# A change to a kernel

A Trainium2 kernel in raw Bass. Each change is traced through the code before it is run; then its result is given, and at the end why.

## The inputs

From the reference program:

~~~python
D_MODEL = 1024
BATCH = 1
SEQ = 1024
DEPTH = 2
N_MEM = 256
D_MAIN = D_MODEL
N_POOL_GROUPS = 4
POOL_WINDOWS = (2, 4, 8, 16)
POOL_GROUP = D_MAIN // N_POOL_GROUPS
FOX_HEADS = 16
FOX_HEAD_DIM = D_MAIN // FOX_HEADS
MEM_HEADS = 4
MEM_HEAD_DIM = 128
D_MEM = MEM_HEADS * MEM_HEAD_DIM
D_MIX = D_MAIN + D_MEM
D_IN = 2 * D_MIX
N_A = DEPTH // 2
N_B = DEPTH - N_A
Q_BLOCK = 128
ALPHA = (2 * DEPTH) ** 0.25
BETA = (8 * DEPTH) ** -0.25
LN_EPS = 1e-5
DEPTH_2 = 1
MIX_WIDTH = D_MODEL
GMLP_WIDTH = MIX_WIDTH // 2
RWKV_WIDTH = MIX_WIDTH - GMLP_WIDTH
HEAD_DIM = 64
GMLP_HEADS = GMLP_WIDTH // HEAD_DIM
RWKV_HEADS = RWKV_WIDTH // HEAD_DIM
CHUNK = 128
DECAY_LORA = 32
ICLR_LORA = 32
GATE_LORA = 96
RWKV_PROJ = 3 * RWKV_WIDTH + DECAY_LORA + ICLR_LORA + GATE_LORA
IN_WIDTH = 2 * GMLP_WIDTH + RWKV_PROJ
N_GROUPS = 4
EXPERTS_PER_GROUP = 8
N_EXPERTS = N_GROUPS * EXPERTS_PER_GROUP
TOP_K = 2
EXPERT_HIDDEN = 512
MOE_BLOCK = 128
RMS_EPS = 1e-6
GN_EPS = 64e-5
def setup_inputs(seed=0):
    out = dict(first_inputs(seed))
    for name, value in second_inputs(seed + 1).items():
        if name != "x":
            out[name + "_2"] = value
    return out
def setup_inputs(seed=0):
    import zlib
    import numpy as np
    out = dict(_drawn_inputs(seed))
    spreads = {}
    factors = {'mem': 2.888,
     'w_mem_kv': 2.747,
     'pool_scale': 3.359,
     'ada_b_2': 4.137,
     'norm1_g_2': 3.245,
     'gmlp_ln_w_2': 8.0,
     'gmlp_ln_b_2': 8.0,
     'gmlp_bs_2': 3.234,
     'rwkv_w2_2': 8.0,
     'rwkv_k_k_2': 21.809,
     'rwkv_k_a_2': 4.827,
     'rwkv_gn_w_2': 8.0,
     'rwkv_gn_b_2': 39.903,
     'norm2_g_2': 3.248,
     'router_group_b_2': 8.0,
     'router_expert_b_2': 25.15}
    for name, (base, spread) in spreads.items():
        noise = np.random.default_rng([zlib.crc32(name.encode()), seed]).standard_normal(out[name].shape)
        drawn = base * np.exp(spread * noise) if base else spread * noise
        out[name] = __import__('jax').numpy.asarray(drawn.astype(out[name].dtype))
    for name, factor in factors.items():
        out[name] = (out[name] * factor).astype(out[name].dtype)
    return out
~~~

## The kernel

This version passes the check below. Parts that the changes do not touch are left out, as marked.

~~~python
import math
from contextlib import ExitStack
import concourse.bass as bass
from concourse import mybir
F32 = mybir.dt.float32
F32R = mybir.dt.float32r
BF16 = mybir.dt.bfloat16
I32 = mybir.dt.int32
U32 = mybir.dt.uint32
ALU = mybir.AluOpType
ACT = mybir.ActivationFunctionType
X = mybir.AxisListType.X
P = 128
D = 1024
S = 1024
NT = S // P
ND = D // P
HALF = 512
NH = S // HALF
# ... lines 20 to 27 left out
MEM_SCALE = 128.0 ** -0.5
# ... lines 29 to 37 left out
        self.banks, self.full, self.free = banks, full, free
        self.n, self.at = 0, {}
    def take(self, key):
        self.at[key] = self.n
        self.n += 1
        before = self.n - len(self.banks)
        return self.banks[self.at[key] % len(self.banks)], (before if before > 0 else None)
    def next(self):
        before = self.n + 1 - len(self.banks)
        return self.banks[self.n % len(self.banks)], (before if before > 0 else None)
    def nth(self, key):
        return self.at[key] + 1
    def bank(self, key):
        return self.banks[self.at[key] % len(self.banks)]
class Chain:
    def __init__(self, sem):
        self.sem, self.n = sem, 0
# ... lines 55 to 62 left out
    def sem(self, name):
        if self.of_stage is None:
            return self.ctx.enter_context(self.nc.semaphore(name))
        self.of_stage.append(self.nc.alloc_semaphore(name=name))
        return self.of_stage[-1]
# ... lines 68 to 79 left out
    bank, free = ring.next()
# ... lines 81 to 85 left out
        self.nc, self.E = nc, E
# ... lines 87 to 91 left out
        E = self.E
# ... lines 93 to 97 left out
        self.nc, self.E, self.used = nc, E, used
# ... lines 99 to 117 left out
        E, cols = self.E, slice(hf * HALF, (hf + 1) * HALF)
# ... lines 119 to 209 left out
def stage_memory_kv(nc, E, A):
    with ExitStack() as st:
        halves, landed = E.kv_w, E.kv_landed
# ... lines 213 to 257 left out
class MemoryAttention:
    def __init__(self, nc, E, layer, ringA, ringD, st):
        self.nc, self.E, self.ringA, self.ringD = nc, E, ringA, ringD
# ... lines 261 to 264 left out
        self.bias = E.sb("mem_bias" + n, [P, NT], ctx=st)
# ... lines 266 to 293 left out
        for hf in range(NH):
# ... lines 295 to 320 left out
        for hf in range(NH):
# ... lines 322 to 324 left out
    def exps(self, act, h):
        nc, ring = self.nc, self.ringA
        for tp in range(NT // 2):
# ... lines 328 to 330 left out
            for j in range(2):
                t = 2 * tp + j
                last = nc.scalar.activation(self.probs[:, t, :], ring.bank(("s", h, tp))[:, j * N_MEM:(j + 1) * N_MEM], ACT.Exp,
                                            bias=self.bias[:, t:t + 1], scale=MEM_SCALE, accum_out=self.total[:, t:t + 1])
# ... lines 335 to 352 left out
        ringA = Ring(E.banks[0:4], E.sem("l0A_full"), E.sem("l0A_free"))
        ringD = Ring(E.banks[4:8], E.sem("l0D_full"), E.sem("l0D_free"))
# ... lines 355 to 486 left out
class NormTurn:
    def __init__(self, nc, E, name, ring, st, rows_set, to, scale, shift):
        self.nc, self.E, self.ring, self.rows_set, self.to, self.scale, self.shift = nc, E, ring, rows_set, to, scale, shift
        self.rows = [E.sb(f"{name}_rows{i}", [P, D], ctx=st) for i in range(2)]
        self.ssq, self.dev, self.inv = (E.sb(f"{name}_{x}", [P, 2], ctx=st) for x in ("ssq", "dev", "inv"))
        self.sq_set, self.dev_set, self.xn_set = (E.sem(f"{name}_{x}") for x in ("sq_set", "dev_set", "xn_set"))
        self.stored = None
# ... lines 494 to 517 left out
    def evacuate(self, act, t, halves=(0, 1)):
        nc, ring = self.nc, self.ring
        for h in halves:
            act.wait_ge(ring.full, ring.nth(("t", t, h)))
            for k in range(4):
                c = 4 * h + k
                last = nc.scalar.activation(self.to[:, c, t * P:(t + 1) * P], ring.bank(("t", t, h))[:, k * P:(k + 1) * P], ACT.Identity,
                                            bias=self.shift[:, c:c + 1], scale=self.scale[:, c:c + 1])
            last.then_inc(ring.free, 1)
def stage_out(nc, E, A, layer, rows_in, rows_out, modulate=False, whole=NY):
    n = f"{layer}"
    with ExitStack() as st:
# ... lines 530 to 541 left out
        shift = E.sb("ln_shift" + n, [P, D], ctx=st)
# ... lines 543 to 546 left out
        NX = 2 if SPLIT else 3
        xs = [E.sb(f"x_tile{n}_{i}", [P, D], ctx=st) for i in range(NX)]
        x_landed = [E.sem(f"x_tile_landed{n}_{i}") for i in range(NX)]
        stored = [E.sem(f"x_stored{n}_{i}") for i in range(NX)]
        ln_landed, x_hi_set, whole_used = E.sem("ln_landed" + n), E.sem("out_x_hi_set" + n), E.sem("whole_used" + n)
        var_set, dev_set, rows_set = E.sem("var_set" + n), E.sem("dev_set" + n), E.sem("rows_set" + n)
        ringD = Ring(E.banks[0:4], E.sem("outD_full" + n), E.sem("outD_free" + n))
        ringA = Ring(E.banks[4:8], E.sem("outA_full" + n), E.sem("outA_free" + n))
        norm = NormTurn(nc, E, "n1", ringA, st, rows_set, E.xT, E.mod[:, ND:2 * ND], E.mod[:, 0:ND]) if modulate else None
        with nc.Block() as block:
            @block.tensor
            def _(pe):
# ... lines 559 to 569 left out
                for t in range(NT):
                    banks = []
# ... lines 572 to 702 left out
class Forget:
    def __init__(self, nc, E, A, ring, room, st):
        self.nc, self.E, self.A, self.ring = nc, E, A, ring
# ... lines 706 to 709 left out
        self.landed, self.stored = E.sem("wf_landed"), E.sem("cum_stored")
# ... lines 711 to 724 left out
        nc, E = self.nc, self.E
        pe.wait_ge(self.set["split"], 1)
        for hf in range(NH):
# ... lines 728 to 734 left out
    def softplus(self, act):
        nc, e, of = self.nc, self.e, self.set
# ... lines 737 to 741 left out
        nc.scalar.activation(e, e, ACT.Ln, bias=self.E.ones[0:FOX_HEADS, 0:1]).then_inc(of["log"], 1)
    def biased(self, dve, link):
        V, ring, of = self.nc.vector, self.ring, self.set
        link(dve, V.memset(self.one, 1.0))
        for hf in range(NH):
# ... lines 747 to 751 left out
    def sums(self, dve, link):
        V, of = self.nc.vector, self.set
# ... lines 754 to 757 left out
def stage_fox(nc, E, A):
# ... lines 759 to 761 left out
    with ExitStack() as st:
# ... lines 763 to 774 left out
        top, bias, total, inv = (E.sb("fox_" + x, [P, 2], ctx=st) for x in ("top", "bias", "total", "inv"))
# ... lines 776 to 1066 left out
        ringA = Ring(E.banks[0:4], E.sem("mA_full"), E.sem("mA_free"))
        ringD = Ring(E.banks[4:8], E.sem("mD_full"), E.sem("mD_free"))
# ... lines 1069 to 1249 left out
RW = 512
HD = 64
NPAIR = RW // P
C = 64
NC = S // C
LORA, GATE_LORA = 32, 96
DECAY = math.exp(-0.5)
LEVELS = 5
UNITS = 4
# ... lines 1259 to 1266 left out
        self.nc, self.E, self.A, self.ring = nc, E, A, ring
# ... lines 1268 to 1273 left out
        self.rows = [E.sb(f"gate_rows{i}", [P, HALF], ctx=st) for i in range(2)]
        self.small, self.stored = E.sem("ada_small"), E.sem("gates_stored")
# ... lines 1276 to 1279 left out
        for to, src in ((self.c_cols[:], A["c_2_cols"]), (self.b[:], A["ada_b_2_cols"]),
                        (gain[:, 0:ND], A["norm1_g_2_cols"]), (gain[:, ND:2 * ND], A["norm2_g_2_cols"])):
# ... lines 1282 to 1284 left out
        for hf in range(2):
# ... lines 1286 to 1294 left out
        for hf in range(2):
# ... lines 1296 to 1302 left out
        V, to = self.nc.vector, self.sum[g % self.SUMS][:]
# ... lines 1304 to 1321 left out
        nc, E, part = self.nc, self.E, self.sum[g % self.SUMS]
        bank, free = self.ring.take(("ada", g))
# ... lines 1324 to 1331 left out
    def take(self, dve, link, g):
        V, E, ring = self.nc.vector, self.E, self.ring
        dve.wait_ge(ring.full, ring.nth(("ada", g)))
        bank = ring.bank(("ada", g))
        if g in self.GATES:
            i, hf = self.GATES.index(g) // 2, g % 2
            dve.wait_ge(self.b_landed[hf], 16 * (i + 1))
            link(dve, V.tensor_tensor(self.rows[hf][:], bank[:], self.rows[hf][:], ALU.add))
            dve.sem_inc(ring.free, 1)
            dve.sem_inc(self.rows_set, 1)
        else:
            V.tensor_tensor(E.mod[:, 4 * g:4 * g + 4], bank[:, 0:4], self.b[:, 4 * g:4 * g + 4], ALU.add).then_inc(ring.free, 1)
    def gains(self, dve, link):
        V, E, ring = self.nc.vector, self.E, self.ring
# ... lines 1346 to 1349 left out
def stage_rwkv_pairs(nc, E, A):
    with ExitStack() as st:
# ... lines 1352 to 1357 left out
        cols = E.sb("rwkv_cols", [P, 12 + 4 * 6], ctx=st)
        mu, w0c, a0c, kkc, kac, rkc = (cols[:, 0:12], *(cols[:, 12 + 4 * i:16 + 4 * i] for i in range(5)))
# ... lines 1360 to 1363 left out
        of_w, of_a = slice(0, LORA), slice(LORA, 2 * LORA)
# ... lines 1365 to 1367 left out
        lw, cl, e2, tmp = (E.sb(x, [P, S], ctx=st) for x in ("lw", "cl", "e2", "tmp"))
        headsel = E.sb("headsel", [P, 2], ctx=st)
        m_up = E.sb("m_up", [P, C], ctx=st)
        m_upeq = E.sb("m_upeq", [P, C], ctx=st)
        m_low0 = E.sb("m_low0", [P, C], ctx=st)
        m_level = E.sb("m_level", [P, LEVELS + 1, C], ctx=st)
        full = E.sb("m_full", [P, P], ctx=st)
        masks_set = E.sem("masks_set")
        r = [E.sb(f"r{i}", [P, S], ctx=st) for i in range(2)]
        k, v, at, bt, rate = (E.sb(x, [P, S], ctx=st) for x in ("k", "v", "at", "bt", "rate"))
        ctr = E.sb("ctr", [P, NC], ctx=st)
        tok = {x: E.sb("tok_" + x, [P, NT, P], ctx=st) for x in "bkv"}
        W = NT * C
        abT, akT, rbT, rkT, Xm, XT, T1 = (E.sb(x, [P, 2, W], ctx=st) for x in ("abT", "akT", "rbT", "rkT", "Xm", "XT", "LX"))
        L = E.sb("L", [P, LEVELS, 2, W], ctx=st)
        aAV, GH = (E.sb(x, [P, 2, NT, 2 * HD], ctx=st) for x in ("aAV", "GH"))
        flat = lambda m: L[:, m - 1, :, :].rearrange("p j n -> p (j n)")
        MTs, Ns, QTs = flat(2), flat(3), flat(4)
        Yi = flat(5).rearrange("p (t n) -> p t n", t=NT)
        ringA = Ring(E.banks[0:4], E.sem("rwA_full"), E.sem("rwA_free"))
        ringD = Ring(E.banks[4:8], E.sem("rwD_full"), E.sem("rwD_free"))
        w_uv = E.sb("w_uv", [P, ND, UVW], ctx=st)
# ... lines 1390 to 1396 stand in the diff
        fill = {("small", 0): 1, ("first", 0): 3}
        for c in range(NPAIR):
            fill |= {("X", c): 1, ("ak", c): 1, ("GH", c): 1, ("N", c): 1}
            if c > 0:
                fill |= {("level", c, 3): 1, ("level", c, 4): 1}
                fill |= {("Yi", c): 2} if c == NPAIR - 1 else {("rk", c): 1, ("level", c, 2): 1}
        units = [(q, t) for q in range(2 * GW // UVW) for t in range(NT)]
        assert sum(fill.values()) == len(units)
        script = [("lora",)]
        front = [("proj", "r"), ("proj", "k"), ("proj", "v"), ("small",), ("sums",)]
        first_front = front[0:2] + front[3:5] + front[2:3]
# ... lines 1408 to 1412 left out
        for c in range(NPAIR):
# ... lines 1414 to 1416 left out
            for m in range(1, LEVELS + 1):
                script.append(("level", c, m))
                script.append(("fill", "level", c, m))
                if c + 1 < NPAIR:
                    f = front[m - 1]
                    script.append((f[0], c + 1, *f[1:]))
# ... lines 1423 to 1428 stand in the diff
                def take(ring, key):
                    bank, free = ring.take(key)
                    wait(pe, ring.free, free)
                    return bank
                def lora():
                    pe.wait_ge(E.w_lora_landed, 16)
                    for i, (lo, n) in enumerate(LORAS):
                        for hf in range(NH):
                            bank = take(ringA, ("lora", i, hf))
# ... lines 1438 to 1441 left out
                def proj(c, kind):
                    m = 3 * c + KIND.index(kind)
                    pe.wait_ge(w_landed[m % NW], 16 * (m // NW + 1))
                    for hf in range(NH):
# ... lines 1446 to 1448 left out
                                                    start=(d == 0), stop=(d == ND - 1))
                        last.then_inc(ringA.full, 1)
                def small_(c):
# ... lines 1452 to 1460 stand in the diff
                    if c == 0:
                        pe.wait_ge(masks_set, E.n_masks)
                    pe.wait_ge(S_["sq"], c + 1)
                    for hf in range(NH):
                        bank = take(ringA, ("n", c, hf))
                        nc.tensor.matmul(bank[:], blocksum[:], tmp[:, hf * HALF:(hf + 1) * HALF], start=True, stop=True).then_inc(ringA.full, 1)
                def turn(c):
                    for x, src in (("v", v), ("k", k), ("b", bt), ("a", at)):
                        if x == "v":
                            pe.wait_ge(S_["shift"], 3 * c + 3)
                        if x == "k":
                            pe.wait_ge(S_["front"], c + 1)
                        for hf in range(NH):
# ... lines 1474 to 1493 left out
                def a_part(c):
                    aT, bT, kT, rT = at, bt, k, r[c % 2]
                    for name, left, right in (("ab", bT, aT), ("X", aT, bT), ("ak", kT, aT), ("rb", bT, rT), ("rk", kT, rT)):
                        banks = [take(ringD, (name, c, j)) for j in range(2)]
                        for t, rows in chunks:
# ... lines 1499 to 1505 stand in the diff
                def level(c, m):
                    for j in range(2):
                        pe.wait_ge(S_["level"], 2 * (LEVELS * c + m - 1) + j + 1)
# ... lines 1509 to 1526 stand in the diff
                    for j in range(2):
                        bank = take(ringA, ("AV", c, j))
                        pe.wait_ge(ringD.free, ringD.nth(("ak", c, j)))
                        for t, rows in chunks:
                            last = nc.tensor.matmul(bank[rows, of(t)], akT[rows, j, of(t)], tok["v"][rows, t, j * HD:(j + 1) * HD], start=True, stop=True)
                        last.then_inc(ringA.full, 1)
                def tail(c):
                    for j in range(2):
                        pe.wait_ge(ringA.free, ringA.nth(("AV", c, j)))
                        pe.wait_ge(ringD.free, ringD.nth(("dXT", c, LEVELS, j)))
                        if j == 1:
                            fill_("GH", c)
                        for th in range(2):
                            bank = take(ringA, ("GH", c, j, th))
                            for t, rows in chunks[8 * th:8 * th + 8]:
                                u = t % UNITS
# ... lines 1543 to 1580 stand in the diff
                         "fill": fill_}
                for name, *args in script:
                    steps[name](*args)
                keep_warm(nc, E, pe, ringA, 10)
            @block.sync
            def _(sp):
                n = 0
                for to, src in ((wa2[of_w, :], A["rwkv_w2_2"][0]), (wa2[of_a, :], A["rwkv_a2_2"][0]),
                                (mu, A["mu_main_cols"]), (mu_x[0][of_w, :], A["mu_w_col"]), (mu_x[0][of_a, :], A["mu_a_col"]), (mu_x[1][:], A["mu_g_col"]),
                                (w0c, A["rwkv_w0_2_cols"]), (a0c, A["rwkv_a0_2_cols"]), (kkc, A["rwkv_k_k_2_cols"]),
# ... lines 1591 to 1664 left out
            def _(pool):
# ... lines 1666 to 1691 left out
                for m in range(0, LEVELS + 1):
# ... lines 1693 to 1698 left out
                    diagonal(m_level[:, m, :])
                done(nc.gpsimd.memset(restart[:], 1.0))
                keep(restart[:].rearrange("p (b n) -> p b n", n=C), [[0, NC], [1, C]], ALU.is_gt, 0, 0)
                done(nc.gpsimd.memset(headsel[:], 1.0))
                keep(headsel[:, 0:1], [[0, 1]], ALU.is_ge, HD - 1, -1)
                keep(headsel[:, 1:2], [[0, 1]], ALU.is_ge, -HD, 1)
                pool.sem_inc(masks_set, E.n_masks)
                for c in range(NPAIR):
# ... lines 1707 to 1713 stand in the diff
                                    pool.wait_ge(S_["stored"], 64 * c)
                            nc.gpsimd.tensor_tensor(L[:, m - 1, j, :].rearrange("p (t n) -> p t n", t=NT), abT[:, j, :].rearrange("p (t n) -> p t n", t=NT),
                                                    m_level[:, m:m + 1, :].broadcast_to([P, NT, C]), ALU.mult).then_inc(S_["level"], 1)
            @block.scalar
            def _(act):
# ... lines 1719 to 1721 left out
                def lora():
                    for i, (_, n) in enumerate(LORAS):
                        for hf in range(NH):
                            bank = got(("lora", i, hf))
                            if i > 0 and hf == 0:
                                act.wait_ge(S_["lora"], i)
                            nc.scalar.copy(z[0:n, 1 + hf * HALF:1 + (hf + 1) * HALF], bank[0:n, :]).then_inc(ringA.free, 1)
                    act.wait_ge(S_["lora"], 1)
                    nc.scalar.activation(xwa[of_w, :], xwa[of_w, :], ACT.Tanh).then_inc(S_["tanh"], 1)
                    act.wait_ge(S_["lora"], 2)
                    nc.scalar.activation(E.xg[:], E.xg[:], ACT.Sigmoid)
                def proj(c, kind):
                    m = 3 * c + KIND.index(kind)
                    for hf in range(NH):
                        bank = got((kind, c, hf))
                        if hf == 0 and m > 0:
# ... lines 1738 to 1745 stand in the diff
                                    act.wait_ge(S_["front"], c)
                                else:
                                    act.wait_ge(ringA.full, ringA.nth(("bonus", c - 1)))
                            nc.scalar.activation(to[:, hf * HALF:(hf + 1) * HALF], bank[:], ACT.Sigmoid, bias=bias[:, c:c + 1]).then_inc(ringA.free, 1)
                    act.wait_ge(S_["shift"], 3 * c + 2)
                    if c > 0:
                        act.wait_ge(S_["front"], c)
                    nc.scalar.activation(tmp[:], k[:], ACT.Square, scale=kkc[:, c:c + 1]).then_inc(S_["sq"], 1)
                def sums(c):
                    for hf in range(NH):
# ... lines 1756 to 1759 left out
                    act.wait_ge(S_["cc"], c + 1)
                    nc.scalar.activation(e2[:], cl[:], ACT.Exp, scale=-1.0).then_inc(S_["exp1"], 1)
                    nc.scalar.activation(cl[:], cl[:], ACT.Exp).then_inc(S_["exp2"], 1)
                    nc.scalar.activation(E.carry[:, c, :], E.carry[:, c, :], ACT.Exp)
                    nc.scalar.activation(lw[:], lw[:], ACT.Exp).then_inc(S_["exp3"], 1)
                def turn(c):
                    for x in "vkba":
                        for hf in range(NH):
                            bank = got(("t" + x, c, hf))
                            if x == "v" and hf == 0 and c > 0:
                                act.wait_ge(S_["rstore"], 16 * c)
                            if x == "a":
                                if hf == 0 and c > 0:
                                    act.wait_ge(ringA.full, ringA.nth(("GH", c - 1, 1, 1)))
                                to = aAV[:, :, 4 * hf:4 * hf + 4, 0:HD].rearrange("p j t n -> p t j n")
                                nc.scalar.copy(to, bank.rearrange("p (t j n) -> p t j n", t=4, j=2)).then_inc(ringA.free, 1)
                            else:
                                nc.scalar.copy(tok[x][:, 4 * hf:4 * hf + 4, :], bank.rearrange("p (t n) -> p t n", t=4)).then_inc(ringA.free, 1)
                    bank = got(("bonus", c))
                    nc.scalar.copy(E.bonus[:, :, 2 * c:2 * c + 2], bank[:, 0:2 * NT].rearrange("p (t j) -> p t j", t=NT)).then_inc(ringA.free, 1)
                turns = iter(units)
                def fill_(*at_):
                    for _ in range(fill.get(at_, 0)):
                        q, t = next(turns)
                        n = q * NT + t
                        bank = got(("uv", q, t))
                        if n >= 2:
# ... lines 1787 to 1792 stand in the diff
                    for j in range(2):
                        bank = got(("AV", c, j))
                        nc.scalar.copy(aAV[:, j, :, HD:2 * HD], bank.rearrange("p (t n) -> p t n", t=NT)).then_inc(ringA.free, 1)
                def level(c, m):
                    for j in range(2):
                        bank = got(("T1", c, m, j))
                        if not (c == 0 and m == 1):
                            before = (c, m - 1) if m > 1 else (c - 1, LEVELS)
                            act.wait_ge(ringD.full, ringD.nth(("dXT", before[0], before[1], j)))
                        nc.scalar.copy(T1[:, j, :], bank[:]).then_inc(ringA.free, 1)
                def tail(c):
                    for j in range(2):
                        if j == 1:
                            fill_("GH", c)
                        for th in range(2):
                            bank = got(("GH", c, j, th))
                            nc.scalar.copy(GH[:, j, 4 * th:4 * th + 4, :], bank.rearrange("p (t n) -> p t n", t=4)).then_inc(ringA.free, 1)
# ... lines 1810 to 1819 left out
            def _(dve):
# ... lines 1821 to 1825 left out
                def lora():
# ... lines 1827 to 1855 left out
                    V.tensor_tensor(lw[:], cl[:], lw[:], ALU.subtract).then_inc(S_["cc"], 1)
                def sums(c):
# ... lines 1858 to 1869 left out
                    link(dve, V.scalar_tensor_tensor(rate[:], R[:], rkc[:, c:c + 1], K[:], ALU.mult, ALU.mult))
                    dve.wait_ge(S_["exp1"], c + 1)
# ... lines 1872 to 1875 left out
                    dve.wait_ge(S_["exp2"], c + 1)
                    link(dve, V.tensor_tensor(R[:], R[:], cl[:], ALU.mult))
                    dve.wait_ge(S_["exp3"], c + 1)
                    V.scalar_tensor_tensor(at[:], at[:], -1.0, lw[:], ALU.mult, ALU.mult).then_inc(S_["front"], 1)
                def turn(c):
                    pass
                def av(c):
                    pass
                def a_part(c):
# ... lines 1885 to 1906 stand in the diff
                        if m < LEVELS:
                            key = ("dX", c, m, j)
                            dve.wait_ge(ringD.full, ringD.nth(key))
                            V.tensor_tensor(Xm[:, j, :], Xm[:, j, :], ringD.bank(key)[:], ALU.add).then_inc(ringD.free, 1)
                        key = ("dXT", c, m, j)
                        dve.wait_ge(ringD.full, ringD.nth(key))
                        V.tensor_tensor(XT[:, j, :], XT[:, j, :], ringD.bank(key)[:], ALU.add).then_inc(ringD.free, 1)
                chunk = lambda to, q: to.rearrange("p (t q n) -> p t q n", q=2, n=HD)[:, :, q, :]
                u3 = lambda x: x.rearrange("p (t n) -> p t n", n=HD)
                def states(c):
                    V = nc.vector
                    for q in range(2):
                        dve.wait_ge(ringD.full, ringD.nth(("MT", c, q)))
                        V.tensor_tensor(chunk(MTs, q), u3(ringD.bank(("MT", c, q))),
                                        E.ident2[:].rearrange("p (o n) -> p o n", o=1).broadcast_to([P, NT, HD]), ALU.add).then_inc(ringD.free, 1)
                    for q in range(2):
                        dve.wait_ge(ringD.full, ringD.nth(("N", c, q)))
                        V.tensor_copy(chunk(Ns, q), u3(ringD.bank(("N", c, q)))).then_inc(ringD.free, 1)
# ... lines 1925 to 1930 left out
                        V.tensor_tensor(chunk(QTs, q), u3(ringD.bank(("Q", c, q))), chunk(r[c % 2][:], q), ALU.add).then_inc(ringD.free, 1)
# ... lines 1932 to 1950 left out
def stage_mix(nc, E, A, rows_in, rows_out, normed_out, y_slots):
# ... lines 1952 to 1954 left out
    with ExitStack() as st:
# ... lines 1956 to 1972 left out
        sq = sb("gn_sq", [P, RW])
        yT_hi, yT_lo = ([sb(f"y2T_{x}{i}", [P, ND, P], F32R) for i in range(2)] for x in ("hi", "lo"))
        NX = 2
# ... lines 1976 to 1990 left out
        ringA = Ring(E.banks[0:2], E.sem("mixA_full"), E.sem("mixA_free"))
        ringO = Ring(E.banks[2:4], E.sem("mixO_full"), E.sem("mixO_free"))
        ringD = Ring(E.banks[4:8], E.sem("mixD_full"), E.sem("mixD_free"))
# ... lines 1994 to 1999 left out
        norm.stored = n_stored
        with nc.Block() as block:
            @block.tensor
            def _(pe):
                def take(ring, key):
                    bank, free = ring.take(key)
                    wait(pe, ring.free, free)
                    return bank
                def chain(c):
# ... lines 2009 to 2015 left out
                    for p in range(NPAIR):
# ... lines 2017 to 2024 left out
                    for h in range(H):
                        last = nc.tensor.matmul(bank[:, h * HD:(h + 1) * HD], wsT[:, h, :], vn[t % 2][:, h * HD:(h + 1) * HD], start=True, stop=True)
                    last.then_inc(ringD.full, 1)
# ... lines 2028 to 2042 stand in the diff
                    pe.wait_ge(sems["ya"], t + 1)
                    pe.wait_ge(sems["yb"], t + 1)
                    for h in range(2):
# ... lines 2046 to 2077 left out
                head = {0: 4, 1: 0, 2: 6}
# ... lines 2079 to 2142 left out
                    sp.wait_ge(sems["rows"], t + 1)
# ... lines 2144 to 2223 left out
                        nc.scalar.activation(sq[:], y[(t - 1) % 2][:, GW:D], ACT.Square).then_inc(sems["sq"], 1)
# ... lines 2225 to 2235 left out
            def _(dve):
# ... lines 2237 to 2239 left out
                heads = lambda ap: ap.rearrange("p (h n) -> p h n", n=HD)
# ... lines 2241 to 2284 left out
                def rwkv_rows(t):
# ... lines 2286 to 2288 left out
                    for j in range(2):
                        head = lambda ap: ap.rearrange("p (c j n) -> p c j n", j=2, n=HD)[:, :, j, :]
# ... lines 2291 to 2299 left out
                    dve.wait_ge(sems["sq"], t + 1)
# ... lines 2301 to 2332 left out
                        ins.then_inc(sems["rows"], 1)
# ... lines 2334 to 2380 left out
def stage_experts(nc, E, A, normed, x_rows, y_slots):
    NR = N_GROUPS + EXPERTS
    with ExitStack() as st:
# ... lines 2384 to 2390 left out
        both = sb("both", [P, NT, EXPERTS], F32R)
# ... lines 2392 to 2395 left out
        before = sb("before", [P, P])
# ... lines 2397 to 2428 left out
        scale, shift = E.mod_rows[:, ND:2 * ND], E.mod_rows[:, 0:ND]
# ... lines 2430 to 2435 left out
        def chunks(ap, x):
# ... lines 2437 to 2525 left out
                    sp.sem_inc(O["through"], 1)
# ... lines 2527 to 2770 left out
                V.tensor_tensor(both[:], one32a[:], one32b[:], ALU.add).then_inc(R["both"], 1)
# ... lines 2772 to 2887 left out
def stage_combine(nc, E, A, y_slots):
    with ExitStack() as st:
# ... lines 2890 to 2893 left out
        sq = sb("c_sq", [P, D])
# ... lines 2895 to 2898 left out
        with nc.Block() as block:
# ... lines 2900 to 2912 left out
            def _(pe):
                right = slice(HALF, D)
# ... lines 2915 to 2943 left out
            def _(dve):
# ... lines 2945 to 2950 left out
                for t in range(NT + 1):
                    if t < NT:
                        left = x[t][:, 0:HALF]
# ... lines 2954 to 2965 left out
def build_program(nc, A):
    with ExitStack() as ctx:
        E = Env(nc, ctx)
        E.psum = ctx.enter_context(nc.psum_tensor("psum", [P, 8 * HALF], F32))
        E.banks = [E.psum[:, i * HALF:(i + 1) * HALF] for i in range(8)]
        E.dve_chain = E.sem("dve_chain")
        E.chain_n = 0
        E.kv_landed = [E.sem(f"mkv_landed{i}") for i in range(2)]
        E.out_stored = E.sem("out_stored")
        E.w0_landed = [E.sem(f"w0_first_landed{i}") for i in range(2)]
        E.wo_first_landed = [E.sem(f"wo_first_landed{i}") for i in range(2)]
        E.wo1_landed = [E.sem(f"wo1_ahead_landed{i}") for i in range(6)]
        E.w_lora_landed = E.sem("w_lora_ahead_landed")
        E.cx_landed = [E.sem(f"cx_landed{t}") for t in range(NT)]
        E.gain_landed = E.sem("final_gain_landed")
        E.mix_ahead = {x: E.sem("mix_ahead_" + x) for x in ("o", "ws", "ln", "small")}
        E.w1_landed = [E.sem(f"w1_landed{i}") for i in range(2)]
        E.ncum_rows = nc.dram_tensor("ncum_rows", (FOX_HEADS, S), F32, kind="Internal").ap()
# ... lines 2984 to 2989 left out
        E.ident = E.sb("ident", [P, P])
        E.ones = E.sb("ones", [P, P])
        E.eps_ln = E.sb("eps_ln", [P, 1])
        E.eps_rms = E.sb("eps_rms", [P, 1])
        E.eps_gn = E.sb("eps_gn", [P, 1])
        E.mod = E.sb("mod", [P, 6 * ND])
        E.mod_rows = E.sb("mod_rows", [P, 2 * ND])
        E.mod_dram = nc.dram_tensor("mod_by_row", (2, D), F32, kind="Internal").ap()
        E.causal = E.sb("causal", [P, P])
        E.icount = E.sb("icount", [P, len(POOL_WINDOWS), PAD])
        E.pool_scale = E.sb("pool_scale", [P, ND])
        E.b_forget = E.sb("b_forget_col", [FOX_HEADS, 1])
        E.gates = nc.dram_tensor("gate_rows_dram", (P, 2 * D), F32, kind="Internal").ap()
# ... lines 3003 to 3007 left out
        halves = lambda name, st: [E.sb(name + n, [P, ND, S], F32R, ctx=st) for n in ("_hi", "_lo")]
# ... lines 3009 to 3101 left out
~~~

## The check

Each version is built for the chip and then run in the instruction-level simulator with its race detector on. The run must end, and the outputs must be finite and agree with the reference within bounds. A version can fail by a data race, a semaphore race, a deadlock, NaN or inf, wrong values, a read of memory that it has not written, or a refusal by the build. The simulator fills memory that was never written with NaN and refuses most reads of bytes that still belong to an earlier tile.

## Change 1, to the kernel above

~~~diff
--- before.py
+++ after.py
@@ -1390,7 +1390,7 @@
         uv_rows = [E.sb(f"uv_rows{i}", [P, UVW], ctx=st) for i in range(2)]
         router_landed = E.sem("router_landed")
         uv_landed, uv_stored = E.sem("w_uv_landed"), [E.sem(f"uv_stored{i}") for i in range(2)]
-        S_ = {x: E.sem("rw_" + x) for x in ("shift", "sq", "cc", "front", "level", "exp1", "exp2", "exp3", "lora", "stored", "tanh", "rstore")}
+        S_ = {x: E.sem("rw_" + x) for x in ("shift", "sq", "cc", "front", "level", "exp1", "exp2", "exp3", "lora", "stored", "tanh", "rstore", "ab")}
         w_in = A["w_in_2"][0].rearrange("(c p) n -> p c n", p=P)
         win = w_in[:, :, 2 * GW:]
         KIND = "rkv"
@@ -1423,6 +1423,7 @@
             script.append(("tail", c))
         chunks = [(t, slice(q * C, (q + 1) * C)) for t in range(NT) for q in range(2)]
         of = lambda t: slice(t * C, (t + 1) * C)
+        other = lambda rows: slice(C - rows.start, P - rows.start)
         with nc.Block() as block:
             @block.tensor
             def _(pe):
@@ -1452,9 +1453,9 @@
                     pe.wait_ge(S_["lora"], 1)
                     pe.wait_ge(S_["tanh"], 1)
                     pe.wait_ge(small, 16 * E.n_small)
-                    for name, rows in (("w", of_w), ("a", of_a)):
-                        for hf in range(NH):
-                            bank = take(ringA, (name, c, hf))
+                    for hf in range(NH):
+                        banks = [take(ringA, (name, c, hf)) for name in "wa"]
+                        for bank, rows in zip(banks, (of_w, of_a)):
                             nc.tensor.matmul(bank[:], wa2[rows, c * P:(c + 1) * P], xwa[rows, hf * HALF:(hf + 1) * HALF],
                                              start=True, stop=True).then_inc(ringA.full, 1)
                 def sums(c):
@@ -1499,7 +1500,8 @@
                             of_chunk = slice(t * P + rows.start, t * P + rows.stop)
                             for j in range(2):
                                 head = slice(j * HD, (j + 1) * HD)
-                                last = nc.tensor.matmul(banks[j][rows, of(t)], left[head, of_chunk], right[head, of_chunk], start=True, stop=True)
+                                to = other(rows) if name == "X" else rows
+                                last = nc.tensor.matmul(banks[j][to, of(t)], left[head, of_chunk], right[head, of_chunk], start=True, stop=True)
                                 if t == NT - 1 and rows.start:
                                     last.then_inc(ringD.full, 1)
                         fill_(name, c)
@@ -1509,18 +1511,18 @@
                         pe.wait_ge(ringD.free, ringD.nth(("X", c, j) if m == 1 else ("dXT", c, m - 1, j)))
                         bank = take(ringA, ("T1", c, m, j))
                         for t, rows in chunks:
-                            last = nc.tensor.matmul(bank[rows, of(t)], L[rows, m - 1, j, of(t)], Xm[rows, j, of(t)], start=True, stop=True)
+                            last = nc.tensor.matmul(bank[rows, of(t)], L[other(rows), m - 1, j, of(t)], Xm[other(rows), j, of(t)], start=True, stop=True)
                         last.then_inc(ringA.full, 1)
                     for j in range(2):
                         pe.wait_ge(ringA.free, ringA.nth(("T1", c, m, j)))
-                        if m < LEVELS:
-                            bank = take(ringD, ("dX", c, m, j))
-                            for t, rows in chunks:
-                                last = nc.tensor.matmul(bank[rows, of(t)], XT[rows, j, of(t)], T1[rows, j, of(t)], start=True, stop=True)
-                            last.then_inc(ringD.full, 1)
-                        bank = take(ringD, ("dXT", c, m, j))
+                        to_X = take(ringD, ("dX", c, m, j)) if m < LEVELS else None
+                        to_XT = take(ringD, ("dXT", c, m, j))
                         for t, rows in chunks:
-                            last = nc.tensor.matmul(bank[rows, of(t)], T1[rows, j, of(t)], XT[rows, j, of(t)], start=True, stop=True)
+                            if m < LEVELS:
+                                last_X = nc.tensor.matmul(to_X[other(rows), of(t)], XT[rows, j, of(t)], T1[rows, j, of(t)], start=True, stop=True)
+                                if t == NT - 1 and rows.start:
+                                    last_X.then_inc(ringD.full, 1)
+                            last = nc.tensor.matmul(to_XT[rows, of(t)], T1[rows, j, of(t)], XT[rows, j, of(t)], start=True, stop=True)
                         last.then_inc(ringD.full, 1)
                 def av(c):
                     pe.wait_ge(ringA.free, ringA.nth(("ta", c, NH - 1)))
@@ -1543,38 +1545,39 @@
                                 last = nc.tensor.matmul(bank[rows, u * P:(u + 1) * P], XT[rows, j, of(t)], aAV[rows, j, t, :], start=True, stop=True)
                             last.then_inc(ringA.full, 1)
                     pe.wait_ge(ringA.free, ringA.nth(("GH", c, 1, 1)))
-                    for q in range(2):
-                        rows = slice(q * C, (q + 1) * C)
-                        bank = take(ringD, ("MT", c, q))
-                        for t in range(NT):
-                            for j in range(2):
-                                o = slice(j * HD, (j + 1) * HD)
-                                last = nc.tensor.matmul(bank[o, of(t)], GH[rows, j, t, 0:HD], tok["b"][rows, t, o], start=True, stop=True)
-                        last.then_inc(ringD.full, 1)
-                    for q in range(2):
-                        rows = slice(q * C, (q + 1) * C)
-                        bank = take(ringD, ("N", c, q))
-                        for t in range(NT):
-                            for j in range(2):
-                                o = slice(j * HD, (j + 1) * HD)
-                                nc.tensor.matmul(bank[o, of(t)], tok["b"][rows, t, o], GH[rows, j, t, HD:2 * HD], start=True, stop=False)
-                                last = nc.tensor.matmul(bank[o, of(t)], tok["k"][rows, t, o], tok["v"][rows, t, o], start=False, stop=True)
-                        last.then_inc(ringD.full, 1)
+                    heads = [slice(j * HD, (j + 1) * HD) for j in range(2)]
+                    halves = [slice(q * C, (q + 1) * C) for q in range(2)]
+                    of_tiles = [(q, rows, j, o) for q, rows in enumerate(halves) for j, o in enumerate(heads)]
+                    banks = [take(ringD, ("MT", c, q)) for q in range(2)]
+                    for t in range(NT):
+                        for q, rows, j, o in of_tiles:
+                            last = nc.tensor.matmul(banks[q][o, of(t)], GH[rows, j, t, 0:HD], tok["b"][rows, t, o], start=True, stop=True)
+                            if t == NT - 1 and j == 1:
+                                last.then_inc(ringD.full, 1)
+                    banks = [take(ringD, ("N", c, q)) for q in range(2)]
+                    for t in range(NT):
+                        for q, rows, j, o in of_tiles:
+                            nc.tensor.matmul(banks[q][o, of(t)], tok["b"][rows, t, o], GH[rows, j, t, HD:2 * HD], start=True, stop=False)
+                        for q, rows, j, o in of_tiles:
+                            last = nc.tensor.matmul(banks[q][o, of(t)], tok["k"][rows, t, o], tok["v"][rows, t, o], start=False, stop=True)
+                            if t == NT - 1 and j == 1:
+                                last.then_inc(ringD.full, 1)
                     fill_("N", c)
-                    for q in range(2):
-                        rows = slice(q * C, (q + 1) * C)
-                        bank = take(ringD, ("Q", c, q))
-                        for t in range(NT):
-                            for j in range(2):
-                                last = nc.tensor.matmul(bank[j * HD:(j + 1) * HD, of(t)], GH[rows, j, t, 0:HD], rbT[rows, j, of(t)], start=True, stop=True)
-                        last.then_inc(ringD.full, 1)
+                    banks = [take(ringD, ("Q", c, q)) for q in range(2)]
+                    for t in range(NT):
+                        for q, rows, j, o in of_tiles:
+                            last = nc.tensor.matmul(banks[q][o, of(t)], GH[rows, j, t, 0:HD], rbT[rows, j, of(t)], start=True, stop=True)
+                            if t == NT - 1 and j == 1:
+                                last.then_inc(ringD.full, 1)
                     for th in range(2):
                         bank = take(ringA, ("Yi", c, th))
-                        for t, rows in chunks[8 * th:8 * th + 8]:
+                        for t in range(UNITS * th, UNITS * (th + 1)):
                             for j in range(2):
-                                to = bank[rows, (t % UNITS) * P + j * HD:(t % UNITS) * P + (j + 1) * HD]
-                                nc.tensor.matmul(to, rbT[rows, j, of(t)], GH[rows, j, t, HD:2 * HD], start=True, stop=False)
-                                last = nc.tensor.matmul(to, rkT[rows, j, of(t)], tok["v"][rows, t, j * HD:(j + 1) * HD], start=False, stop=True)
+                                cols = slice((t % UNITS) * P + j * HD, (t % UNITS) * P + (j + 1) * HD)
+                                for rows in halves:
+                                    nc.tensor.matmul(bank[rows, cols], rbT[rows, j, of(t)], GH[rows, j, t, HD:2 * HD], start=True, stop=False)
+                                for rows in halves:
+                                    last = nc.tensor.matmul(bank[rows, cols], rkT[rows, j, of(t)], tok["v"][rows, t, heads[j]], start=False, stop=True)
                         last.then_inc(ringA.full, 1)
                     fill_("Yi", c)
                 steps = {"lora": lora, "proj": proj, "small": small_, "sums": sums, "turn": turn, "A": a_part, "AV": av, "level": level, "tail": tail,
@@ -1707,7 +1710,7 @@
                     for m in range(1, LEVELS + 1):
                         for j in range(2):
                             if m == 1:
-                                pool.wait_ge(ringD.free, ringD.nth(("ab", c, j)))
+                                pool.wait_ge(S_["ab"], 2 * c + j + 1)
                             if c > 0:
                                 pool.wait_ge(ringA.full, ringA.nth(("T1", c - 1, m, j)))
                                 if m == 2:
@@ -1738,8 +1741,8 @@
                             act.wait_ge(S_["shift"], m)
                         nc.scalar.copy(z[:, 1 + hf * HALF:1 + (hf + 1) * HALF], bank[:]).then_inc(ringA.free, 1)
                 def small_(c):
-                    for name, to, bias in (("w", lw, w0c), ("a", rate, a0c)):
-                        for hf in range(NH):
+                    for hf in range(NH):
+                        for name, to, bias in (("w", lw, w0c), ("a", rate, a0c)):
                             bank = got((name, c, hf))
                             if c > 0 and hf == 0:
                                 if name == "w":
@@ -1787,6 +1790,13 @@
                             act.wait_ge(uv_stored[n % 2], 16 * (n // 2))
                         nc.scalar.copy(uv_rows[n % 2][:], bank[:, 0:UVW]).then_inc(ringA.free, 1)
                 def a_part(c):
+                    if c > 0:
+                        act.wait_ge(S_["level"], 2 * LEVELS * c)
+                    for j in range(2):
+                        act.wait_ge(ringD.full, ringD.nth(("ab", c, j)))
+                        for rows in (slice(0, C), slice(C, P)):
+                            last = nc.scalar.copy(abT[other(rows), j, :], ringD.bank(("ab", c, j))[rows, :])
+                        last.then_inc(S_["ab"], 1)
                     for name in ("ab", "X", "ak", "rb", "rk"):
                         fill_(name, c)
                 def av(c):
@@ -1885,22 +1895,21 @@
                     V = nc.vector
                     if c > 0:
                         dve.wait_ge(ringA.full, ringA.nth(("Yi", c - 1, 1)))
-                        dve.wait_ge(S_["level"], 2 * LEVELS * c)
                     wide = lambda m: m.rearrange("p (o n) -> p o n", o=1).broadcast_to([P, NT, C])
                     u3 = lambda x: x.rearrange("p (t n) -> p t n", t=NT)
-                    for name, to, m in (("ab", abT, m_up), ("X", Xm, m_low0), ("ak", akT, m_up), ("rb", rbT, m_upeq), ("rk", rkT, m_upeq)):
+                    for name, to, m in (("ab", XT, None), ("X", Xm, m_low0), ("ak", akT, m_up), ("rb", rbT, m_upeq), ("rk", rkT, m_upeq)):
                         for j in range(2):
                             key = (name, c, j)
                             dve.wait_ge(ringD.full, ringD.nth(key))
-                            if name != "X":
+                            if name == "ab":
+                                link(dve, V.tensor_tensor(u3(to[:, j, :]), u3(ringD.bank(key)), m_level[:, 0:1, :].broadcast_to([P, NT, C]), ALU.mult))
+                                dve.wait_ge(S_["ab"], 2 * c + j + 1)
+                            if name == "X":
+                                link(dve, V.tensor_tensor(u3(to[:, j, :]), u3(ringD.bank(key)), wide(m[:]), ALU.mult))
+                            if name in ("ab", "X"):
+                                V.tensor_tensor(u3(to[:, j, :]), u3(to[:, j, :]), wide(E.ident2[:]), ALU.add).then_inc(ringD.free, 1)
+                            else:
                                 V.tensor_tensor(u3(to[:, j, :]), u3(ringD.bank(key)), wide(m[:]), ALU.mult).then_inc(ringD.free, 1)
-                                if name == "ab":
-                                    dve.wait_ge(ringD.free, ringD.nth(key))
-                                    link(dve, V.tensor_tensor(u3(XT[:, j, :]), u3(abT[:, j, :]), m_level[:, 0:1, :].broadcast_to([P, NT, C]), ALU.mult))
-                                    link(dve, V.tensor_tensor(u3(XT[:, j, :]), u3(XT[:, j, :]), wide(E.ident2[:]), ALU.add))
-                            else:
-                                link(dve, V.tensor_tensor(u3(Xm[:, j, :]), u3(ringD.bank(key)), wide(m[:]), ALU.mult))
-                                V.tensor_tensor(u3(Xm[:, j, :]), u3(Xm[:, j, :]), wide(E.ident2[:]), ALU.add).then_inc(ringD.free, 1)
                 def level(c, m):
                     V = nc.vector
                     for j in range(2):
@@ -2028,15 +2037,16 @@
                 def rwkv_rows(t):
                     pe.wait_ge(landed["qt"][t % 2], 16 * (t // 2 + 1))
                     pe.wait_ge(sems["T"], min(2 * t + 2, NC))
-                    for j in range(2):
-                        bank = take(ringD, ("y", t, j))
-                        rows = slice(j * HD, (j + 1) * HD)
+                    banks = [take(ringD, ("y", t, j)) for j in range(2)]
+                    for p in range(NPAIR):
                         for q in range(2):
-                            for p in range(NPAIR):
-                                last = nc.tensor.matmul(bank[q * C:(q + 1) * C, p * HD:(p + 1) * HD],
+                            for j in range(2):
+                                rows = slice(j * HD, (j + 1) * HD)
+                                last = nc.tensor.matmul(banks[j][q * C:(q + 1) * C, p * HD:(p + 1) * HD],
                                                         stream["qt"][t % 2][rows, p * P + q * C:p * P + (q + 1) * C],
                                                         T[(2 * t + q) % 5][rows, p * HD:(p + 1) * HD], start=True, stop=True)
-                        last.then_inc(ringD.full, 1)
+                                if p == NPAIR - 1 and q == 1:
+                                    last.then_inc(ringD.full, 1)
                     bank = take(ringD, ("g", t))
                     nc.tensor.matmul(bank[:], E.xg[:, t * P:(t + 1) * P], g2[:], start=True, stop=True).then_inc(ringD.full, 1)
                 def turn(t):
~~~

### Trace

1. The hunks, in order.
 - `S_` gains semaphore "ab".
 - `other(rows)` is added: 0:64 gives 64:128, and 64:128 gives 0:64.
 - PE `small_`: hf becomes the outer loop, with two ringA banks taken together.
 - PE `a_part`: "X" is written to `other(rows)`.
 - PE `level`: L and Xm are read at `other(rows)`. dX goes to `other(rows)`, interleaved with dXT in two ringD banks.
 - PE `tail`: MT, N, Q and Yi are interleaved over q and j.
 - Pool: waits on `S_["ab"]` instead of `ringD.free`.
 - ACT `small_`: same reorder as the PE. ACT `a_part`: copies ab banks with halves swapped into abT.
 - DVE `a_part`: builds XT from the ab bank, no longer writes abT, and loses its level wait.
 - `stage_mix` `rwkv_rows`: two y banks are interleaved.

2. `small_`. The PE takes w0, a0 and runs two matmuls, then takes w1, a1. ACT now visits w0, a0, w1, a1, so `nth` and visiting order agree. Banks are four consecutive ring slots. Row tiles at partitions 0 and 32 write different banks, so the Trainium skill's rule (PSUM page: different row tiles must not write one bank and quadrant together) is kept. The guards under `hf == 0` still come before the first write of lw and of rate. Closed.

3. Does the swapped layout give the same mathematics? abT holds chunk 0 at partitions 64:128. L multiplies by `m_level[:, m:m+1, :]`, which has 64 columns. Its construction is left out, so equality of the two halves and containment in m_up cannot be checked in print. Xm gets m_low0 and ident2, both 64 wide, from a bank written in the swapped place. T1: `bank[rows]` takes `L[other(rows)]` and `Xm[other(rows)]`, both operands on the same partitions, output in natural place. dX: XT[rows], T1[rows] into `to_X[other(rows)]`, added to swapped Xm. dXT stays natural. The layouts are consistent at m = 1, 3 and 5. At m = 5 there is no dX and `to_X` is None, never indexed.

4. Can two row tiles meet in one quadrant? In T1, quadrants 0-1 always come from row tile 64 and quadrants 2-3 from row tile 0. In dX the pairing is the same, and in dXT it is the straight one. In `a_part` bank j is always fed by head j. In MT, N and Q, bank q is fed only by `rows` of q. In y, bank j is fed only by rows of j. Yi keeps bank[rows] from rows. No quadrant has two row tiles in flight.

5. Are accumulation groups broken by a neighbour's start? For N at t = 0 the starts hit (bank0, 0:64), (bank0, 64:128), (bank1, 0:64), (bank1, 64:128): four distinct bank and quadrant pairs. Their four continuations follow before t = 1. Yi: starts on rows 0:64 and 64:128, then both continuations, then the next columns. The zero region is bank times written quadrants, so no open group loses its bits.

6. Increments and rings. dX is signalled at t = 7, rows.start = 64, just before the last dXT matmul, which signals dXT. PE matmuls complete in program order (TensorE page of the Trainium skill), so counts rise in take order: dX, dXT. After dX's signal DVE changes Xm[:, j], whose T1 reads for both j are already complete. XT is changed only after the last dXT. For MT, q0 signals at j = 1 and then q1; N and Q are alike. In y, j = 0 then j = 1 at p = 3, q = 1. Taking two of four banks ahead requires only frees of items already issued. No cycle.

7. Removed waits. DVE's `S_["level"]` wait protected abT from overwrite while Pool read it. The writer is now ACT, and it waits `2 * LEVELS * c` (10 at c = 1, 30 at c = 3) before its copies. DVE's Yi wait remains for akT, rbT and rkT. Pool's new wait is `2c + j + 1`: 1, 2 at c = 0 and 7, 8 at c = 3. ACT increments once per j, on the second half copy, and the ScalarE queue is strict FIFO. ACT's c-1 tail duties come before A(c) in the script, so the PE tail and Pool can finish. No deadlock appears.

8. T1 at m = 1 waits for free of ("X", c, j). DVE releases ab on the XT identity add and X afterwards, so XT is complete too. The in-place adds follow a `link` on the multiply. ACT's copy moves 64 partitions from start 0 to start 64 and back, fp32 PSUM to SBUF, with nothing odd in the operands.

9. Who reads the ab bank, and when? PE signals `ringD.full` for ("ab", c, j). ACT: `act.wait_ge(ringD.full, ringD.nth(("ab", c, j)))`, then copies of `ringD.bank(("ab", c, j))[rows, :]`. DVE: `dve.wait_ge(ringD.full, ringD.nth(key))`, then a multiply reading `ringD.bank(key)` on all 128 partitions. `dve.wait_ge(S_["ab"], 2 * c + j + 1)` stands after that multiply, so it guards only the release. At c = 0, j = 0 both engines wake from the same increment and read one bank in the same quadrants: DVE 0:128, ACT 0:64 then 64:128.

10. Could some other line order these reads? ACT's level wait at c > 0 names Pool's work. DVE's Yi wait names PE's work. Neither mentions the other's read of this j. The old code had DVE read the bank alone and Pool read SBUF abT. The PSUM page of the Trainium skill states that ScalarE-read with VectorE-read on one bank and quadrant at once raises `PSUM_COLLISION`, reads against reads included, and mostly returns wrong data. The question of ordering therefore stays open: nothing orders them, in any of the 8 (c, j) cases.

11. Weighing. Arithmetic, ring order, accumulation and buffer reuse hold as far as printed. The mask construction is the one unseen dependency. The remaining fault is two engines reading the same ab bank without order, first met at c = 0, j = 0. It is a read-read pair, so a detector that considers only writes would let it through. By the stated chip rule it is a bank conflict, and that is the forecast, with real doubt.

Verdict before the run: it fails with a data race (chance of passing: 42 in 100).

### Result

The version failed with a data race.

~~~text
PsumBankConflict: PSUM bank conflict (core 0): Activation READ(psum) and the earlier DVE READ(psum) both use PSUM bank 4, partitions 0-31, and nothing orders them: the earlier instruction is DVE instruction #1546 and engine Activation is only synchronized with DVE instructions through #1545.
Prior Instruction I-19040 : DVE TensorTensor wait:S[rwD_full]>=1 out=[dt.float32@XT_set:[[1024, 128], [1, 512]]] in=[dt.float32@psum_set+2048:[[4096, 128], [1, 512]], dt.float32@m_level_set:[[384, 128], [0, 8], [1, 64]]] op=AluOpType.mult  update:S[dve_chain]++1
Current Instruction I-18501 : ACT TensorCopy wait:S[rwD_full]>=1 out=[dt.float32@abT_set+65536:[[1024, 64], [1, 512]]] in=[dt.float32@psum_set+2048:[[4096, 64], [1, 512]]] 
~~~

## Trying a fix

Steps 9 and 10 found this. ACT copy I-18501 and DVE multiply I-19040 both wait only `rwD_full>=1`, then read bank 4 for ("ab", 0, 0). Waiting for `S_["ab"]` before the multiply orders ACT first, on an increment that already exists.

~~~diff
--- before.py
+++ after.py
@@ -1903,6 +1903,6 @@
                             dve.wait_ge(ringD.full, ringD.nth(key))
                             if name == "ab":
+                                dve.wait_ge(S_["ab"], 2 * c + j + 1)
                                 link(dve, V.tensor_tensor(u3(to[:, j, :]), u3(ringD.bank(key)), m_level[:, 0:1, :].broadcast_to([P, NT, C]), ALU.mult))
-                                dve.wait_ge(S_["ab"], 2 * c + j + 1)
                             if name == "X":
                                 link(dve, V.tensor_tensor(u3(to[:, j, :]), u3(ringD.bank(key)), wide(m[:]), ALU.mult))
~~~

ACT raises `S_["ab"]` on its second half copy, so both copies end before DVE reads that bank, for every c and j. DVE already needed this count before the release, and ACT's copies need nothing from that multiply, so no new cycle arises. While DVE reads the j = 0 bank, ACT may read j = 1, which is another bank. The remaining risk is the left-out mask construction, since `abT` is now unmasked, or another hidden conflict; both look small. Chance of passing: 88 in 100.

The patched version passed the check.

The run confirms that, with the wait ahead of the multiply, no other fault appears in the simulator; the patched version was not run on a chip. The patch cures the fault: DVE's read of each ab bank now follows both of ACT's half copies. It gives up the overlap of the two reads of one bank. The swapped layout and the interleaving stay. The hunks passed together, so none is proven alone.

## Why change 1 failed

The deciding rule is on the PSUM page of the Trainium skill: two engines on one bank and quadrant at once collide, reads against reads included. That page reports error 1004 and wrong read data, so an overlap harms a chip too; this version on a chip: not run. Before the change DVE alone read the ab bank, and its `m_level` multiply and Pool read `abT` in SBUF.

The trace in hindsight. Steps 9 and 10 decided it, and they hold. Step 3 left the mask construction open, and step 7's "come before A(c) in the script" rested on left-out script lines. Step 11's doubt, that a detector that considers only writes "would let it through", is settled: the checker reports read against read. The patched version keeps the swapped layout and the interleaving and passed, which answers the mask and deadlock doubts for the simulator.

To carry over. When a change gives a second engine an access, read or write, to one PSUM bank and quadrant, check that one engine's access waits for the other's to finish; a wait that stands only before the bank's release comes too late, and a full semaphore on which both engines wait does not order them against each other.
